# A change to a kernel

A Trainium2 kernel in raw Bass. Each change is traced through the code before it is run; then its result is given, and at the end why.

## The inputs

From the reference program:

~~~python
D_MODEL = 1024
BATCH = 1
SEQ = 512
DEPTH = 2
N_MIXERS = 2
SSD_EXPAND = 2
D_INNER = SSD_EXPAND * D_MODEL
HEAD_DIM = 64
N_SSD_HEADS = D_INNER // HEAD_DIM
N_SSD_GROUPS = 4
HEADS_PER_GROUP = N_SSD_HEADS // N_SSD_GROUPS
D_STATE = 128
SSD_CONV = 4
CHUNK = 128
D_XBC = D_INNER + 2 * N_SSD_GROUPS * D_STATE
D_IN_PROJ = D_INNER + D_XBC + N_SSD_HEADS
DT_MIN = 1e-3
DT_MAX = 1e-1
A_MIN = 1.0
A_MAX = 16.0
POOL_WINDOWS = (2, 4, 8, 16)
N_POOL_GROUPS = len(POOL_WINDOWS)
POOL_GROUP_DIM = D_MODEL // N_POOL_GROUPS
D_FF = 2816
FFN_CONV = 3
EPS = 1e-6
kernel_name = 'hybrid_ssd_pool_convffn_trunk'
~~~

The reference program's inputs, by name, type and shape:

~~~text
x: float32 [1, 512, 1024]
ssd_w_in: float32 [1, 1024, 5152]
ssd_conv_w: float32 [1, 4, 3072]
ssd_conv_b: float32 [1, 3072]
ssd_dt_bias: float32 [1, 32]
ssd_a_log: float32 [1, 32]
ssd_d: float32 [1, 32]
ssd_norm_w: float32 [1, 2048]
ssd_w_out: float32 [1, 2048, 1024]
pool_w: float32 [1, 4, 256, 256]
pool_scale: float32 [1, 1024]
ffn_w_up: float32 [2, 1024, 5632]
ffn_conv_w: float32 [2, 3, 5632]
ffn_conv_b: float32 [2, 5632]
ffn_w_down: float32 [2, 2816, 1024]
norm_mix_pre: float32 [2, 1024]
norm_mix_post: float32 [2, 1024]
norm_ffn_pre: float32 [2, 1024]
norm_ffn_post: float32 [2, 1024]
~~~

## The kernel

This version passes the check below. Parts that the changes do not touch are left out, as marked.

~~~python
from contextlib import ExitStack
import concourse.bass as bass
from concourse import mybir
F32 = mybir.dt.float32
F32R = mybir.dt.float32r
ALU = mybir.AluOpType
ACT = mybir.ActivationFunctionType
P = 128
EPS = 1e-6
POOL_WINDOWS = (2, 4, 8, 16)
EDGE = 16
def hybrid_trunk(nc, x, ssd_w_in, ssd_conv_w, ssd_conv_b, ssd_dt_bias, ssd_a_log, ssd_d, ssd_norm_w,
                 ssd_w_out, pool_w, pool_scale, ffn_w_up, ffn_conv_w, ffn_conv_b, ffn_w_down,
                 norm_mix_pre, norm_mix_post, norm_ffn_pre, norm_ffn_post, out):
    T, D = x.shape[1:]
    DB = D // P
    NCH = T // P
    HALF = T // 2
    D_INNER = ssd_w_out.shape[1]
    IB = D_INNER // P
    HEADS = ssd_a_log.shape[1]
    G = 4
    HPG = HEADS // G
    HD = D_INNER // HEADS
# ... lines 25 to 30 left out
    QPG = IB // G
    OFF = [(0, 1), (0, 2), (0, 3), (1, 2), (1, 3), (2, 3)]
    assert (T, DB, NCH, IB, HPG, HD, CB, FB) == (512, 8, 4, 16, 8, 64, 24, 22)
# ... lines 34 to 77 left out
            par_pieces.append(((row + done) // P, (row + done) % P, k, src[done:done + k, :]))
            done += k
    with ExitStack() as ctx:
        def sb(name, shape, dt=F32, scope=ctx):
            return scope.enter_context(nc.sbuf_tensor(name, shape, dt))
        def sem(name):
            return ctx.enter_context(nc.semaphore(name))
        bank = ctx.enter_context(nc.psum_tensor("bank", [P, 8, T], F32))
        xres = sb("xres", [P, NCH, D])
        h_hi = sb("h_hi", [P, DB, T], F32R)
        h_lo = sb("h_lo", [P, DB, T], F32R)
        raw = [sb(f"raw{s}", [P, SLAB]) for s in range(2)]
        w_hi = [sb(f"w_hi{s}", [P, SLAB], F32R) for s in range(2)]
        w_lo = [sb(f"w_lo{s}", [P, SLAB], F32R) for s in range(2)]
# ... lines 92 to 98 stand in the diff
        post_b = sb("post_b", [P, D])
        ss_f, rms_f, rr_f = (sb(n, [P, 4, NCH]) for n in ("ss_f", "rms_f", "rr_f"))
        ss_x, rms_x, rr_x = (sb(n, [P, 4, NCH]) for n in ("ss_x", "rms_x", "rr_x"))
        win_main = sb("win_main", [P, len(POOL_WINDOWS), P])
        win_edge = sb("win_edge", [P, len(POOL_WINDOWS), EDGE])
        win_carry = sb("win_carry", [P, len(POOL_WINDOWS), EDGE])
        KB = 256
        with ExitStack() as scope:
            par_rows = sb("par_rows", [P, PAR_TILES, P], scope=scope)
        mixer = ExitStack()
        xbc = sb("xbc", [P, CB, T], scope=mixer)
        with ExitStack() as scope:
            cb_diag = [sb(f"cb_diag{s}", [P, T], scope=scope) for s in range(2)]
            cb_off = [sb(f"cb_off{s}", [P, len(OFF), P], scope=scope) for s in range(2)]
            xdt = sb("xdt", [P, T], scope=scope)
            xde = sb("xde", [P, len(OFF), P], scope=scope)
            decay = sb("decay", [P, 2, 2, T], scope=scope)
            from_start = sb("from_start", [P, 2, T], scope=scope)
            gate = sb("gate", [P, T], scope=scope)
            sq = sb("sq", [P, T], scope=scope)
# ... lines 119 to 127 stand in the diff
            heads_in = sb("heads_in", [P, 3, HEADS], scope=scope)
            neg_a = sb("neg_a", [P, HEADS], scope=scope)
            d_pair = sb("d_pair", [P, IB], scope=scope)
        mixer.close()
        with ExitStack() as scope:
            sb("gap_y", [P, 32 * KB], scope=scope)
            y_hi = [sb(f"y_hi{s}", [P, 2, T], F32R, scope=scope) for s in range(2)]
            y_lo = [sb(f"y_lo{s}", [P, 2, T], F32R, scope=scope) for s in range(2)]
        with ExitStack() as scope:
            act_hi = sb("act_hi", [P, FB, T], F32R, scope=scope)
            act_lo = sb("act_lo", [P, FB, T], F32R, scope=scope)
        with ExitStack() as scope:
            sb("gap_w", [P, 8], scope=scope)
            wf_hi = [sb(f"wf_hi{s}", [P, SLAB], F32R, scope=scope) for s in range(2)]
            wf_lo = [sb(f"wf_lo{s}", [P, SLAB], F32R, scope=scope) for s in range(2)]
            sb("gap_f", [P, 16 * KB - 8], scope=scope)
            stage = sb("stage", [P, NCH, D], scope=scope)
# ... lines 145 to 147 left out
        with ExitStack() as scope:
            sb("gap_dt", [P, 64 * KB], scope=scope)
            wdt_raw = sb("wdt_raw", [P, DB, HEADS], scope=scope)
            wdt_hi = sb("wdt_hi", [P, DB, HEADS], F32R, scope=scope)
            wdt_lo = sb("wdt_lo", [P, DB, HEADS], F32R, scope=scope)
        ac_dram = nc.dram_tensor("ac_dram", (HEADS, T), F32, kind="Internal").ap()
        slab_in = [sem("slab_in0"), sem("slab_in1")]
        part_in, part_hi, part_lo = sem("part_in"), sem("part_hi"), sem("part_lo")
        hi_ready, lo_ready = sem("hi_ready"), sem("lo_ready")
        pool_scaled = sem("pool_scaled")
        blk_done, dt_mm, z_done = sem("blk_done"), sem("dt_mm"), sem("z_done")
        rows_used, f_done = sem("rows_used"), sem("f_done")
        consts, consts_step, win_ready = sem("consts"), sem("consts_step"), sem("win_ready")
        params_in, heads_loaded = sem("params_in"), sem("heads_loaded")
        par_T, par_ready = sem("par_T"), sem("par_ready")
        x_in = [sem(f"x_in{c}") for c in range(NCH)]
        pre_in, post_in, second_in = sem("pre_in"), sem("post_in"), sem("second_in")
        f_sq, f_rms, f_rr, t_ready, x_new = sem("f_sq"), sem("f_rms"), sem("f_rr"), sem("t_ready"), sem("x_new")
        x_sq, x_rms, x_rr, xn_ready = sem("x_sq"), sem("x_rms"), sem("x_rr"), sem("xn_ready")
        pre_spread, pre_kept, xn_half = sem("pre_spread"), sem("pre_kept"), sem("xn_half")
        tr_done, h_hi_ready, h_ready = sem("tr_done"), sem("h_hi_ready"), sem("h_ready")
        out_stored = sem("out_stored")
        half_done, half_sq, half_part, half_scaled, half_out = (sem("half_done"), sem("half_sq"), sem("half_part"),
                                                                sem("half_scaled"), sem("half_out"))
        wdt_in, wdt_hi_ready, wdt_ready = sem("wdt_in"), sem("wdt_hi_ready"), sem("wdt_ready")
        dt_feat_ready, dt_T = sem("dt_feat_ready"), sem("dt_T")
        dt_vec, dt_act, cum_ready, end_ready = sem("dt_vec"), sem("dt_act"), sem("cum_ready"), sem("end_ready")
        ac_rows_mm, ac_rows_ready, ac_stored = sem("ac_rows_mm"), sem("ac_rows_ready"), sem("ac_stored")
        rows_in, fs_in = [sem("rows_in0"), sem("rows_in1")], [sem("fs_in0"), sem("fs_in1")]
        conv_tap, conv_part, conv_done, conv_silu = sem("conv_tap"), sem("conv_part"), sem("conv_done"), sem("conv_silu")
        cb_mm, diag_ready, off_ready = sem("cb_mm"), sem("diag_ready"), sem("off_ready")
        x_tok_mm, xdt_ready, xde_ready = sem("x_tok_mm"), sem("xdt_ready"), sem("xde_ready")
        diff_ready, relu_ready, exp_ready, m_ready = sem("diff_ready"), sem("relu_ready"), sem("exp_ready"), sem("m_ready")
# ... lines 181 to 186 stand in the diff
        PRIMED = {
            "vector": [u_ready, act_ready],
        }
        def prime(eng, name):
            for s in PRIMED[name]:
                eng.sem_inc(s, 1)
        def col(name, i):
            c = ROWS[name] + i
            return par[:, c:c + 1] if isinstance(i, int) else par[:, bass.ds(c, 1)]
        def by_cols(tile):
            return tile[:].rearrange("p (k n) -> p k n", n=2 * P)
        def by_rows(tile):
            return tile[:].rearrange("p (k n) -> p k n", n=D)
        def by_group(tile):
            return tile[:].rearrange("p (g k n) -> p g k n", g=G, k=2)
# ... lines 202 to 214 left out
        def split_hi(act, n, i=0, freed=None):
            act.wait_ge(slab_in[n % 2], 16 * (n // 2 + 1) + 16 * i)
            if freed is not None:
                act.wait_ge(*freed)
            act.activation(w_parts(n, i)[0][:], raw[n % 2][:], ACT.Copy).then_inc(hi_ready, 1)
        def split_lo(dve, n, i=0):
            dve.wait_ge(hi_ready, n + 1 + 2 * i)
            hi, lo = w_parts(n, i)
            dve.tensor_tensor(lo[:], raw[n % 2][:], hi[:].bitcast(F32), ALU.subtract).then_inc(lo_ready, 1)
# ... lines 224 to 229 left out
        def first_part_hi(act):
            act.wait_ge(part_in, 16)
            act.activation(w_hi[0][:, FIRST_PART], raw[0][:, FIRST_PART], ACT.Copy).then_inc(part_hi, 1)
# ... lines 233 to 235 left out
        def first_part_lo(dve):
            dve.wait_ge(part_hi, 1)
            dve.tensor_tensor(w_lo[0][:, FIRST_PART], raw[0][:, FIRST_PART], w_hi[0][:, FIRST_PART].bitcast(F32),
                              ALU.subtract).then_inc(part_lo, 1)
        def last_part_lo(dve):
            dve.wait_ge(hi_ready, 1)
            dve.wait_ge(part_lo, 1)
            dve.tensor_tensor(w_lo[0][:, LAST_PART], raw[0][:, LAST_PART], w_hi[0][:, LAST_PART].bitcast(F32),
                              ALU.subtract).then_inc(lo_ready, 1)
# ... lines 245 to 248 left out
        def block_product(pe, dst, slot, j):
            wh, wl, c = by_cols(w_hi[slot]), by_cols(w_lo[slot]), slice(j * P, (j + 1) * P)
            for k in range(DB):
                mm = three_passes(pe, dst, wh[:, k, c], wl[:, k, c], h_hi[:, k, :], h_lo[:, k, :],
                                  k == 0, k == DB - 1)
            return mm
# ... lines 255 to 263 left out
        LAST = NCH - 1
        HALVES = [slice(0, T), slice(T, 2 * T)]
# ... lines 266 to 320 left out
        def scale_dve(dve, v, c, pre, pre_ready):
# ... lines 322 to 331 left out
            for j, done in enumerate((xn_half, xn_ready)):
                half = slice(j * T, (j + 1) * T)
# ... lines 334 to 336 left out
        PAR_BANK, IDLE_BANK, PRE_BANK = 3, 0, 2
        def feature_bank(v, c, j):
            return (4 + 2 * (c % 2) if v == 0 else 2 * c) + j
        def transposes_pe(pe, v, c):
# ... lines 341 to 345 left out
            for j in range(2):
                if halved:
                    pe.wait_ge(*((xn_half, HALVED.index((v, c)) + 1) if j == 0 else (xn_ready, 4 * v + c + 1)))
                for q in range(4):
                    mm = pe.transpose(bank[:, feature_bank(v, c, j), cs(q)], stage[:, c, cs(4 * j + q)], ident[:])
                mm.then_inc(tr_done, 1)
        def features_act(act, v, c):
            for j in range(2):
                act.wait_ge(tr_done, 8 * v + 2 * c + j + 1)
                act.activation(h_hi[:, 4 * j:4 * j + 4, cs(c)], chunked(bank[:, feature_bank(v, c, j), :]),
                               ACT.Copy).then_inc(h_hi_ready, 1)
        def features_dve(dve, v, c):
            for j in range(2):
                dve.wait_ge(h_hi_ready, 8 * v + 2 * c + j + 1)
                dve.tensor_tensor(h_lo[:, 4 * j:4 * j + 4, cs(c)], chunked(bank[:, feature_bank(v, c, j), :]),
                                  h_hi[:, 4 * j:4 * j + 4, cs(c)].bitcast(F32), ALU.subtract).then_inc(h_ready, 1)
        def keep_busy_pe(pe, n):
            for _ in range(n):
                pe.transpose(bank[:, IDLE_BANK, 0:P], ident[:], ident[:])
# ... lines 365 to 371 stand in the diff
        def keep_pre_act(act):
            act.wait_ge(xn_ready, 2)
            act.activation(pre_b[:, :], pre_view(), ACT.Copy).then_inc(pre_kept, 1)
        def first_scale_dve(dve):
            dve.wait_ge(x_rms, 1)
            dve.reciprocal(rr_x[:, 0, 0:1], rms_x[:, 0, 0:1]).then_inc(x_rr, 1)
            dve.wait_ge(x_rr, 1)
            for j, done in enumerate((xn_half, xn_ready)):
                dve.wait_ge(pre_spread, j + 1)
                dve.scalar_tensor_tensor(stage[:, 0, j * T:(j + 1) * T], xres[:, 0, j * T:(j + 1) * T],
                                         rr_x[:, 0, 0:1], bank[:, PRE_BANK + j, :], ALU.mult,
                                         ALU.mult).then_inc(done, 1)
        def params_pe(pe):
            pe.wait_ge(params_in, 16 * len(par_pieces))
            pe.wait_ge(pre_kept, 1)
            for t in range(PAR_TILES):
                mm = pe.transpose(bank[:, PAR_BANK, cs(t)], par_rows[:, t, :], ident[:])
            mm.then_inc(par_T, 1)
        def first_slab_hi(pe, n, part):
            if n == 0 and part == 0:
                pe.wait_ge(part_hi, 1)
            elif n == 0 or part == 0:
                pe.wait_ge(hi_ready, n + 1)
        def first_slab_lo(pe, n, part):
            if n == 0 and part == 0:
                pe.wait_ge(part_lo, 1)
            elif n == 0 or part == 0:
                pe.wait_ge(lo_ready, n + 1)
        def first_blocks_pe(pe, v, slabs, between):
            for half in range(2):
                ts, seen = slice(half * HALF, (half + 1) * HALF), 8 * v + 4 * half + 2
                for s in range(2):
                    wh, wl = (by_cols(t) for t in w_parts(slabs + s))
                    for turn, (w, x) in enumerate(((wh, h_hi), (wh, h_lo), (wl, h_hi))):
                        for part in range(2):
                            if half == 0 and turn == 0:
                                first_slab_hi(pe, slabs + s, part)
                            if half == 0 and turn == 2:
                                first_slab_lo(pe, slabs + s, part)
                            if s == 0 and turn == 0:
                                pe.wait_ge(h_hi_ready, seen + part + 1)
                            if s == 0 and turn == 1:
                                pe.wait_ge(h_ready, seen + part + 1)
                            for j in range(2):
                                if half == 0 and s == 0 and turn == 0 and part == 0 and v:
                                    pe.wait_ge(h_ready, 8 * v + j + 1)
                                if half == 0 and s == 1 and turn == 0 and part == 0 and v == 0 and j == 1:
                                    pe.wait_ge(par_ready, 1)
                                for k in range(4 * part, 4 * part + 4):
                                    mm = pe.matmul(bank[:, 2 * s + j, ts], w[:, k, j * P:(j + 1) * P], x[:, k, ts],
                                                   start=turn == 0 and k == 0, stop=turn == 2 and k == DB - 1)
                                if half == 1 and turn == 2 and part == 1:
                                    mm.then_inc(blk_done, 1)
# ... lines 425 to 428 left out
        def other_taps(dve, count, part, slot, source, weights):
            dve.wait_ge(conv_tap, count + 1)
            n = len(weights)
            for j, w in enumerate(weights):
                back = j + 1
                if j:
                    dve.wait_ge(conv_part, part + j)
                dve.scalar_tensor_tensor(tmp[:, slot, back:], bank[:, source, 0:T - back], w,
# ... lines 437 to 466 left out
        def small(ap):
            return ap.rearrange("p (c h) -> p c h", h=HEADS)
        DT_STEPS = 16
        def dt_feat_act(act):
            act.wait_ge(dt_mm, 1)
            act.activation(sq[0:HEADS, :], bank[0:HEADS, 7, :], ACT.Copy).then_inc(dt_feat_ready, 1)
        def dt_chain_act(act):
# ... lines 474 to 476 left out
            act.activation(e_dt[:], v_dt[:], ACT.Abs).then_inc(dt_act, 1)
            act.wait_ge(dt_act, 2)
            act.activation(e_dt[:], e_dt[:], ACT.Exp, scale=-1.0).then_inc(dt_act, 1)
            act.wait_ge(dt_vec, 2)
            act.activation(l_dt[:], u_dt[:], ACT.Ln).then_inc(dt_act, 1)
        def ac_rows_act(act):
            act.wait_ge(ac_rows_mm, 1)
            act.activation(gate[0:HEADS, :], bank[0:HEADS, 7, :], ACT.Copy).then_inc(ac_rows_ready, 1)
        def dt_decays_act(act):
            act.wait_ge(cum_ready, 1)
            act.activation(a_cum[:], small(bank[:, 2, 0:NCH * HEADS]), ACT.Copy).then_inc(dt_act, 1)
            act.activation(chunk_decay[:], small(bank[:, 3, 0:NCH * HEADS]), ACT.Exp).then_inc(dt_act, 1)
            act.wait_ge(dt_vec, DT_STEPS)
            act.activation(to_end[:], to_end[:], ACT.Exp).then_inc(dt_act, 1)
        def dt_chain_dve(dve):
            n = [0]
            def step(ins):
                n[0] += 1
                ins.then_inc(dt_vec, 1)
                dve.wait_ge(dt_vec, n[0])
            def over_chunks(row):
                return row.unsqueeze(1).to_broadcast([P, NCH, HEADS])
            dve.wait_ge(heads_loaded, 48)
            dve.wait_ge(dt_T, 1)
            step(dve.tensor_tensor(v_dt[:], small(bank[:, 7, 0:NCH * HEADS]), over_chunks(heads_in[:, 0, :]),
                                   ALU.add))
            dve.wait_ge(dt_act, 3)
            step(dve.tensor_scalar(u_dt[:], e_dt[:], 1.0, None, ALU.add))
            step(dve.tensor_scalar(d_dt[:], u_dt[:], -1.0, None, ALU.add))
            step(dve.tensor_scalar(z_dt[:], d_dt[:], 0.0, None, ALU.is_equal))
            step(dve.tensor_tensor(d_dt[:], d_dt[:], z_dt[:], ALU.add))
            step(dve.reciprocal(d_dt[:], d_dt[:]))
            step(dve.tensor_tensor(d_dt[:], d_dt[:], e_dt[:], ALU.mult))
            dve.wait_ge(dt_act, 4)
            step(dve.tensor_tensor(l_dt[:], l_dt[:], z_dt[:], ALU.add))
            step(dve.tensor_tensor(d_dt[:], d_dt[:], l_dt[:], ALU.mult))
            step(dve.tensor_scalar(v_dt[:], v_dt[:], 0.0, None, ALU.max))
            step(dve.tensor_tensor(dt[:], v_dt[:], d_dt[:], ALU.add))
            step(dve.tensor_scalar(neg_a[:, :], neg_a[:, :], -1.0, None, ALU.mult))
            step(dve.tensor_tensor(a_dt[:], dt[:], over_chunks(neg_a[:, :]), ALU.mult))
            pairs = heads_in[:, 2, :].rearrange("p (j h) -> p j h", h=2)
            step(dve.tensor_copy(d_pair[0:HD, :], pairs[0:HD, :, 0]))
            step(dve.tensor_copy(d_pair[HD:P, :], pairs[HD:P, :, 1]))
            assert n[0] == DT_STEPS - 1
        def dt_to_end_dve(dve):
            dve.wait_ge(dt_act, 6)
            dve.tensor_tensor(to_end[:], small(bank[:, 3, 0:NCH * HEADS]), a_cum[:],
                              ALU.subtract).then_inc(dt_vec, 1)
# ... lines 525 to 533 left out
        def dt_split_act(act):
            act.wait_ge(wdt_in, 16)
            act.activation(wdt_hi[:], wdt_raw[:], ACT.Copy).then_inc(wdt_hi_ready, 1)
        def dt_split_dve(dve):
            dve.wait_ge(wdt_hi_ready, 1)
            dve.tensor_tensor(wdt_lo[:], wdt_raw[:], wdt_hi[:].bitcast(F32), ALU.subtract).then_inc(wdt_ready, 1)
        def dt_product_pe(pe):
            pe.wait_ge(wdt_ready, 1)
            for k in range(DB):
                mm = three_passes(pe, bank[0:HEADS, 7, :], wdt_hi[:, k, :], wdt_lo[:, k, :], h_hi[:, k, :],
                                  h_lo[:, k, :], k == 0, k == DB - 1)
            mm.then_inc(dt_mm, 1)
        def dt_transpose_pe(pe):
            pe.wait_ge(dt_feat_ready, 1)
            for c in range(NCH):
                mm = pe.transpose(bank[:, 7, c * HEADS:(c + 1) * HEADS], sq[0:HEADS, cs(c)], ident[0:HEADS, 0:HEADS])
            mm.then_inc(dt_T, 1)
        def dt_sums_pe(pe):
            pe.wait_ge(dt_vec, 13)
            for c in range(NCH):
                mm = pe.matmul(bank[0:HEADS, 7, cs(c)], a_dt[:, c, :], upper[:], start=True, stop=True)
            mm.then_inc(ac_rows_mm, 1)
# ... lines 556 to 562 stand in the diff
        SUM_BANK = [0, 0, 0, 2]
        def decay_load(sp, p):
            if p >= 2:
                sp.wait_ge(yd_mm, p - 1)
            sp.dma_start(decay[:, p % 2, :, :], ac_dram[2 * p:2 * p + 2, :].rearrange("h t -> (h t)").unsqueeze(
                0).to_broadcast([P, 2 * T]).rearrange("p (h t) -> p h t", t=T)).then_inc(rows_in[p % 2], 16)
        def start_load(sp, p):
            if p >= 2:
                sp.wait_ge(y_step, 3 * (p - 2) + 1)
            for h in range(2):
                sp.dma_start(from_start[h * HD:(h + 1) * HD, p % 2, :],
                             ac_dram[2 * p + h:2 * p + h + 1, :].to_broadcast([HD, T])).then_inc(fs_in[p % 2], 16)
        def by_head(ap):
            return ap.rearrange("p (h d) -> p h d", d=HD)
        def cb_pe(pe, g):
# ... lines 578 to 581 left out
            else:
                pe.wait_ge(conv_silu, X0)
                pe.wait_ge(diag_ready, 3 * g)
                pe.wait_ge(off_ready, 3 * g)
            if g >= 2:
                pe.wait_ge(grms_ready, g - 1)
            for c in range(NCH):
                n = T - c * P
                mm = pe.matmul(bank[:, CB_BANK[c], CB_AT[c]:CB_AT[c] + n], xbc[:, IB + g, cs(c)],
                               xbc[:, IB + G + g, c * P:T], start=True, stop=True)
            mm.then_inc(cb_mm, 1)
        def off_act(act, g):
            act.wait_ge(cb_mm, g + 1)
            if g >= 2:
                act.wait_ge(yo_mm, QPG * (g - 1))
            off = cb_off[g % 2]
            for j, (i, b, n) in enumerate(((0, 0, 3), (3, 2, 2), (5, 3, 1))):
                act.wait_ge(diag_ready, 3 * g + j + 1)
                act.activation(off[:, i:i + n, :], chunked(bank[:, b, P:P + n * P]), ACT.Copy).then_inc(off_ready, 1)
        def diag_dve(dve, g):
            dve.wait_ge(cb_mm, g + 1)
            diag = chunked(cb_diag[g % 2][:, :])
            dve.tensor_tensor(diag[:, 0, :], bank[:, 0, 0:P], upper[:], ALU.mult).then_inc(diag_ready, 1)
            dve.tensor_tensor(diag[:, 1, :], bank[:, 2, 0:P], upper[:], ALU.mult).then_inc(diag_ready, 1)
            dve.tensor_tensor(diag[:, 2:4, :], chunked(bank[:, 3, :])[:, 0:3:2, :],
                              upper[:].unsqueeze(1).to_broadcast([P, 2, P]), ALU.mult).then_inc(diag_ready, 1)
        def x_tok_pe(pe, p):
            pe.wait_ge(conv_silu, X0 + p + 1)
            if p:
                pe.wait_ge(xdt_ready, p)
                pe.wait_ge(xde_ready, 3 * p)
            for c in range(NCH):
                mm = pe.transpose(bank[:, TOK_BANK, cs(c)], xbc[:, p, cs(c)], ident[:])
            mm.then_inc(x_tok_mm, 1)
        def z_pe(pe, p):
            n = S_Z + 2 * (p // 2)
            if p % 2 == 0:
                pe.wait_ge(lo_ready, n + 1)
            if p:
                pe.wait_ge(gate_ready, p)
# ... lines 622 to 643 stand in the diff
                pe.wait_ge(off_ready, 3 * (p // QPG + 1))
            if p:
                pe.wait_ge(y_step, 3 * (p - 1) + 1)
            for c in range(1, NCH):
                froms = [i for i, (a, b) in enumerate(OFF) if b == c]
                for i in froms:
                    mm = pe.matmul(bank[:, YO_BANK, cs(c)], xde[:, i, :], cb_off[p // QPG % 2][:, i, :],
                                   start=i == froms[0], stop=i == froms[-1])
            mm.then_inc(yo_mm, 1)
            pe.wait_ge(xdt_ready, p + 1)
            pe.wait_ge(m_ready, p + 1)
            if p:
                pe.wait_ge(y_step, 3 * (p - 1) + 2)
            for c in range(NCH):
                for h in range(2):
                    mm = pe.matmul(bank[h * HD:(h + 1) * HD, YD_BANK, cs(c)],
                                   xdt[:, c * P + h * HD:c * P + (h + 1) * HD], decay[:, p % 2, h, cs(c)],
                                   start=True, stop=True)
            mm.then_inc(yd_mm, 1)
        def scan_pe(pe, k):
# ... lines 664 to 667 left out
            if k % QPG == 0 and k:
                sums_pe(pe, k // QPG - 1)
# ... lines 670 to 672 left out
            elif k + 2 == IB:
# ... lines 674 to 676 left out
                pe.wait_ge(grms_ready, G - 1)
                out_chunk(pe, 0, 0)
            if k % QPG == 2 and k < IB - QPG:
                cb_pe(pe, k // QPG + 1)
# ... lines 681 to 696 left out
        def square_act(act, p):
            act.wait_ge(y_done, p + 1)
            if p % QPG == 0:
                if p:
                    act.wait_ge(sum_mm, p // QPG)
                act.activation(sq_sum[:, :], xbc[:, p, :], ACT.Square).then_inc(ysq_ready, 1)
            else:
                if p > 1:
                    act.wait_ge(ysq_added, squares_added(p))
                act.activation(sq[:, :], xbc[:, p, :], ACT.Square).then_inc(ysq_ready, 1)
        def add_squares_pool(pool, p):
            pool.wait_ge(ysq_ready, p + 1)
            if squares_added(p):
                pool.wait_ge(ysq_added, squares_added(p))
            pool.tensor_tensor(sq_sum[:, :], sq_sum[:, :], sq[:, :], ALU.add).then_inc(ysq_added, 1)
        def rms_act(act, g):
            act.wait_ge(sum_mm, g + 1)
            act.wait_ge(yn_ready, QPG * g)
            act.activation(group_scale[:, :], bank[:, SUM_BANK[g], :], ACT.Sqrt, bias=eps[:, 0:1],
                           scale=1.0 / (D_INNER // G)).then_inc(grms_ready, 1)
        def y_hi_act(act, s):
            act.wait_ge(yn_ready, 2 * s + 2)
            if s >= 2:
                act.wait_ge(rows_used, s - 1)
            else:
                act.wait_ge(cb_mm, G)
            act.activation(y_hi[s % 2][:, :, :], xbc[:, 2 * s:2 * s + 2, :], ACT.Copy).then_inc(y_hi_ready, 1)
        def scan_act(act, k):
            n = S_X + 2 + k
            if k and k + 1 < IB:
                tap_act(act, X0 + k + 1)
            if k:
                square_act(act, k - 1)
            if k % 2 == 0:
# ... lines 731 to 736 stand in the diff
            if k % QPG == 1 and k > QPG:
                rms_act(act, k // QPG - 1)
            if k + 1 < IB:
                decay_act(act, k + 1)
            if k % QPG == QPG - 1 and k < IB - 1:
                off_act(act, k // QPG + 1)
            if k == IB - 3:
                y_hi_act(act, 0)
            if k == IB - 2:
                y_hi_act(act, 1)
            if k == IB - 1:
                square_act(act, k)
        def diff_dve(dve, p):
            dve.wait_ge(rows_in[p % 2], 16 * (p // 2 + 1))
            rows = decay[:, p % 2, :, :].rearrange("p h (c l) -> p h c l", l=P)
            a_s = a_cum[:, :, 2 * p:2 * p + 2].rearrange("p c h -> p h c")
            dve.tensor_tensor(rows, a_s.unsqueeze(3).to_broadcast([P, 2, NCH, P]), rows,
                              ALU.subtract).then_inc(diff_ready, 1)
        def mask_dve(dve, p):
            g = p // QPG
            dve.wait_ge(exp_ready, p + 1)
            dve.wait_ge(diag_ready, 3 * (g + 1))
            dve.tensor_tensor(decay[:, p % 2, :, :], decay[:, p % 2, :, :],
                              cb_diag[g % 2][:, :].unsqueeze(1).to_broadcast([P, 2, T]), ALU.mult).then_inc(m_ready, 1)
        def x_dt_dve(dve, p):
# ... lines 762 to 766 left out
            dve.tensor_tensor(xdt[:, :].rearrange("p (c h d) -> p c h d", h=2, d=HD), tok,
                              dt[:, :, heads].unsqueeze(3).to_broadcast([P, NCH, 2, HD]),
# ... lines 769 to 792 left out
        def grr_dve(dve, g, chunks):
            dve.wait_ge(grms_ready, g + 1)
            for c in chunks:
                ins = dve.reciprocal(group_scale[:, cs(c)], group_scale[:, cs(c)])
                if c == NCH - 1:
                    ins.then_inc(gs_ready, 1)
        def norm_dve(dve, p):
            dve.wait_ge(gs_ready, p // QPG + 1)
            dve.wait_ge(ysq_ready, p + 1)
            dve.scalar_tensor_tensor(xbc[:, p, :], xbc[:, p, :], col("ssd_norm", p), group_scale[:, :], ALU.mult,
                                     ALU.mult).then_inc(yn_ready, 1)
        def y_lo_dve(dve, s):
            dve.wait_ge(y_hi_ready, s + 1)
            dve.tensor_tensor(y_lo[s % 2][:, :, :], xbc[:, 2 * s:2 * s + 2, :], y_hi[s % 2][:, :, :].bitcast(F32),
                              ALU.subtract).then_inc(y_ready, 1)
        def scan_dve(dve, k):
            n, q, g = S_X + 2 + k, k % QPG, k // QPG
            if k and k + 1 < IB:
                taps_dve(dve, X0 + k + 1)
            if k % 2 == 0:
                split_lo(dve, n)
            if k + 1 < IB:
                diff_dve(dve, k + 1)
            if q == 2 and 0 < g < G - 1:
# ... lines 817 to 822 stand in the diff
            y_dve(dve, k)
            if k + 1 < IB:
                x_dt_dve(dve, k + 1)
                mask_dve(dve, k + 1)
            else:
                split_lo(dve, n)
            if q == 1 and 0 < g < G - 1:
                grr_dve(dve, g - 1, [0, 1])
            if k == IB - 2:
                grr_dve(dve, G - 2, [0, 1])
            for p in range(2 * QPG):
                if k == [QPG * (p // QPG) + 6, QPG * (p // QPG) + 7, QPG * (p // QPG) + 8, QPG * (p // QPG) + 8][p % QPG]:
                    norm_dve(dve, p)
            if k == IB - 3:
                y_lo_dve(dve, 0)
            if k == IB - 2:
                y_lo_dve(dve, 1)
        def rows_chunk(pe, n, xs, c, first=False, last=False, between=None):
            wh, wl = (by_rows(t) for t in w_parts(n))
            for k, (xh, xl) in enumerate(xs):
                for x, w, start, stop in ((xh, wh, first and k == 0, False), (xh, wl, False, False),
                                          (xl, wh, False, last and k == 1)):
                    for j in range(2):
                        mm = pe.matmul(bank[:, 2 * c + j, :], x[:, cs(c)], w[:, k, j * T:(j + 1) * T],
                                       start=start, stop=stop)
                if between is not None and k == 0:
                    between()
            return mm
        def first_rows(pe, n, xs, banks_read):
            for c in range(NCH):
                if c == 2:
                    pe.wait_ge(*banks_read)
                mm = rows_chunk(pe, n, xs, c, first=True)
            mm.then_inc(rows_used, 1)
        def next_rows(pe, n, xs):
            for c in range(NCH):
                mm = rows_chunk(pe, n, xs, c)
            mm.then_inc(rows_used, 1)
        def rows_by_half(pe, n, xs, c):
            wh, wl = (by_rows(t) for t in w_parts(n))
            for j in range(2):
                ts = HALVES[j]
                for k, (xh, xl) in enumerate(xs):
                    pe.matmul(bank[:, 2 * c + j, :], xh[:, cs(c)], wh[:, k, ts], start=False, stop=False)
                    pe.matmul(bank[:, 2 * c + j, :], xh[:, cs(c)], wl[:, k, ts], start=False, stop=False)
                    mm = pe.matmul(bank[:, 2 * c + j, :], xl[:, cs(c)], wh[:, k, ts], start=False, stop=k == 1)
                mm.then_inc(half_done if j == 0 else f_done, 1)
        def last_rows(pe, n, xs, ready, chunk0=None, chunk1=None, halved=False):
# ... lines 871 to 877 left out
            rows_chunk(pe, n + 1, xs[1], 2, last=True).then_inc(f_done, 1)
            if chunk0 is not None:
                chunk0()
            rows_chunk(pe, n, xs[0], 3)
            if halved:
                rows_by_half(pe, n + 1, xs[1], 3)
            else:
                rows_chunk(pe, n + 1, xs[1], 3, last=True, between=chunk1).then_inc(f_done, 1)
        def out_xs(s):
            return [(y_hi[s % 2][:, k, :], y_lo[s % 2][:, k, :]) for k in range(2)]
        def out_chunk(pe, s, c):
            return rows_chunk(pe, S_OUT + s, out_xs(s), c, first=s == 0)
        def out_open_pe(pe):
            pe.wait_ge(gate_ready, IB)
# ... lines 892 to 901 stand in the diff
            out_chunk(pe, 1, 3)
            out_chunk(pe, 1, 1).then_inc(rows_used, 1)
        def out_pe(pe):
            for s in range(2, OUT_SLABS - 1):
                pe.wait_ge(lo_ready, S_OUT + s + 1)
                pe.wait_ge(y_ready, s + 1)
                if s < OUT_SLABS - 2:
                    next_rows(pe, S_OUT + s, out_xs(s))
                else:
                    last_rows(pe, S_OUT + s, [out_xs(s), out_xs(s + 1)], (y_ready, OUT_SLABS),
                              lambda: transposes_pe(pe, 1, 0), lambda: transposes_pe(pe, 1, 1))
        def down_xs(s):
            return [(act_hi[:, 2 * s + k, :], act_lo[:, 2 * s + k, :]) for k in range(2)]
        def down_pe(pe, l, chunk0=None, chunk1=None):
# ... lines 916 to 938 left out
        def up_act(act, l, i):
# ... lines 940 to 958 left out
            for j in range(2):
                act.wait_ge(u_ready, 1 + FB * l + j + 1 + 2 * i)
                act.activation(act_hi[:, bass.ds(2 * i + j, 1), :].rearrange("p a l -> p (a l)"),
                               tmp[:, 2 + j, :], ACT.Copy).then_inc(act_hi_ready, 1)
        def up_dve(dve, l, i):
# ... lines 964 to 975 left out
            for j in range(2):
                blk = bass.ds(2 * i + j, 1)
                dve.wait_ge(act_hi_ready, FB * l + j + 1 + 2 * i)
                dve.tensor_tensor(act_lo[:, blk, :].rearrange("p a l -> p (a l)"), tmp[:, 2 + j, :],
                                  act_hi[:, blk, :].rearrange("p a l -> p (a l)").bitcast(F32),
                                  ALU.subtract).then_inc(act_ready, 1)
        def down_freed(l, s):
            return (blk_done, CB + 2 * FB * l + 2 * FB) if s == 1 else (rows_used, 6 + 9 * l + s - 1)
        def pool_mix_pe(pe, c):
# ... lines 985 to 987 left out
            for j in range(2):
                for q in range(4):
                    b, at = 4 * j + q, q * P
                    w = b // 2
                    if c == 0:
                        mm = pe.matmul(bank[:, j, at:at + P], stage[:, 0, cs(b)], win_main[:, w, :],
                                       start=True, stop=True)
                    else:
                        pe.matmul(bank[:, 2 * c + j, at:at + P], stage[:, c, cs(b)], win_main[:, w, :],
                                  start=True, stop=False)
                        mm = pe.matmul(bank[:, 2 * c + j, at:at + EDGE], stage[:, c - 1, cs(b)], win_carry[:, w, :],
                                       start=False, stop=True)
                mm.then_inc(tr_done, 1)
        def pool_group_pe(pe, c):
# ... lines 1002 to 1005 left out
            for w in range(G):
                dst = bank[:, 2 * c + w // 2, (w % 2) * HALF:(w % 2 + 1) * HALF]
                for k in range(2):
# ... lines 1009 to 1011 left out
                    mm = pe.matmul(dst, xl, wh[:, w, k, :], start=False, stop=k == 1)
            mm.then_inc(f_done, 1)
        def pool_weights_dve(dve):
# ... lines 1015 to 1017 left out
            scale = pool_scale_b[:, :].rearrange("p (g n) -> p g n", g=G).unsqueeze(2).to_broadcast([P, G, 2, HALF])
# ... lines 1019 to 1028 left out
        def _(sp):
# ... lines 1030 to 1039 left out
            for j, src in enumerate((ssd_dt_bias, ssd_a_log, ssd_d)):
                sp.dma_start(heads_in[:, j, :], src[0:1, :].to_broadcast([P, HEADS])).then_inc(heads_loaded, 16)
# ... lines 1042 to 1045 left out
            sp.dma_start(pre_b[:, :], row_of(norm_ffn_pre, 0)).then_inc(pre_in, 16)
# ... lines 1047 to 1055 left out
            sp.dma_start(ac_dram, gate[0:HEADS, :]).then_inc(ac_stored, 16)
# ... lines 1057 to 1072 left out
            for l in range(2):
# ... lines 1074 to 1077 left out
                if l == 0:
# ... lines 1079 to 1081 left out
                    sp.dma_start(pre_b[:, :], row_of(norm_mix_pre, 1)).then_inc(pre_in, 16)
# ... lines 1083 to 1098 left out
                sp.dma_start(out_chunks[c], xres[:, c, :]).then_inc(out_stored, 16)
            for h in range(2):
                sp.wait_ge(half_out, h + 1)
                sp.dma_start(out_chunks[LAST][:, HALVES[h]], xres[:, LAST, HALVES[h]]).then_inc(out_stored, 16)
            sp.wait_ge(out_stored, 16 * (LAST + 2))
        @block.gpsimd
        def _(pool):
            n = [0]
            def step(ins):
                n[0] += 1
                ins.then_inc(consts_step, 1)
                pool.wait_ge(consts_step, n[0])
            pool.memset(par_rows[:, PAR_TILES - 1, :], 0.0).then_inc(consts, 1)
            pool.memset(eps[:], EPS).then_inc(consts, 1)
            step(pool.memset(ident[:], 0.0))
# ... lines 1114 to 1120 stand in the diff
                step(pool.memset(win_main[:, g, :], 1.0 / w))
                step(pool.memset(win_edge[:, g, :], 1.0 / w))
                step(pool.memset(win_carry[:, g, :], 1.0 / w))
                for t in range(w - 1):
                    step(pool.memset(win_main[:, g, t:t + 1], 1.0 / (t + 1)))
                for tile, n_t in ((win_main, P), (win_edge, EDGE)):
                    step(pool.affine_select(out=tile[:, g, :], in_=tile[:, g, :], compare_op=ALU.is_ge, fill=0.0,
                                            base=0, pattern=[[1, n_t]], channel_multiplier=-1))
                    step(pool.affine_select(out=tile[:, g, :], in_=tile[:, g, :], compare_op=ALU.is_ge, fill=0.0,
                                            base=w - 1, pattern=[[-1, n_t]], channel_multiplier=1))
                    step(pool.tensor_tensor(tile[:, g, :], tile[:, g, :], ident[:, 0:n_t], ALU.subtract))
# ... lines 1132 to 1138 stand in the diff
            pool.tensor_copy(win_main[:, :, 0:EDGE], win_edge[:, :, :]).then_inc(win_ready, 1)
        @block.tensor
        def _(pe):
            pe.wait_ge(consts, 4)
            keep_busy_pe(pe, 4)
            spread_pre_pe(pe)
            keep_busy_pe(pe, 4)
            transposes_pe(pe, 0, 0)
            transposes_pe(pe, 0, 1)
            keep_busy_pe(pe, 4)
            first_blocks_pe(pe, 0, S_BC, {(0, 1): [lambda: params_pe(pe)], (0, 2): [lambda: transposes_pe(pe, 0, 2)],
                                          (1, 1): [lambda: transposes_pe(pe, 0, 3)]})
            dt_product_pe(pe)
            for n in range(4, X0):
# ... lines 1153 to 1189 left out
        def _(act):
            act.dma_start(pre_b[0:1, :], norm_mix_pre[0:1, :]).then_inc(pre_in, 16)
# ... lines 1192 to 1222 left out
            split_hi(act, S_X, 0, (blk_done, 6))
            ac_rows_act(act)
            dt_decays_act(act)
            silu_act(act, 5)
            tap_act(act, 6)
            silu_act(act, 6)
            tap_act(act, 7)
            split_hi(act, S_Z, 0, (blk_done, X0))
            silu_act(act, 7)
            off_act(act, 0)
            tap_act(act, X0)
            relu_act(act, 0)
            silu_act(act, X0)
            tap_act(act, X0 + 1)
# ... lines 1237 to 1242 stand in the diff
                split_hi(act, S_OUT + s, 0, (rows_used, s - 1))
            split_hi(act, S_UP[0], 0, (y_ready, OUT_SLABS))
            f_stats_act(act, 0, 0)
            f_stats_act(act, 0, 1)
            x_stats_act(act, 1, 0)
            split_hi(act, S_UP[0] + 1, 0)
            x_stats_act(act, 1, 1)
            f_stats_act(act, 0, 2)
            features_act(act, 1, 0)
            features_act(act, 1, 1)
            f_stats_act(act, 0, 3)
            x_stats_act(act, 1, 2)
            split_hi(act, S_UP[0] + 2, 0, (f_done, 4))
            x_stats_act(act, 1, 3)
# ... lines 1257 to 1304 left out
        def _(dve):
# ... lines 1306 to 1316 left out
            scale_dve(dve, 0, 2, pre_b, (pre_kept, 1))
# ... lines 1318 to 1320 left out
            scale_dve(dve, 0, 3, pre_b, (pre_kept, 1))
# ... lines 1322 to 1330 left out
            taps_dve(dve, 4)
            dt_chain_dve(dve)
            taps_dve(dve, 5)
            split_lo(dve, S_X)
            dt_to_end_dve(dve)
            end_factors_dve(dve)
            taps_dve(dve, 6)
            taps_dve(dve, 7)
            split_lo(dve, S_Z)
            diag_dve(dve, 0)
            diff_dve(dve, 0)
            taps_dve(dve, X0)
            x_dt_dve(dve, 0)
            taps_dve(dve, X0 + 1)
            mask_dve(dve, 0)
# ... lines 1346 to 1351 stand in the diff
                y_lo_dve(dve, s)
                split_lo(dve, S_OUT + s)
                if s == 2:
                    grr_dve(dve, G - 1, [0, 1])
                if s == 3:
                    grr_dve(dve, G - 1, [2, 3])
                    for p in range(IB - QPG, IB):
                        norm_dve(dve, p)
            split_lo(dve, S_UP[0])
            renew_dve(dve, 0, 0, post_b, mix_post0)
            post_norm_dve(dve, 0, 1, post_b, mix_post0)
            scale_dve(dve, 1, 0, pre_b, ffn_pre0)
            residual_dve(dve, 0, 1)
            split_lo(dve, S_UP[0] + 1)
            scale_dve(dve, 1, 1, pre_b, ffn_pre0)
# ... lines 1367 to 1371 left out
            scale_dve(dve, 1, 2, pre_b, ffn_pre0)
            residual_dve(dve, 0, 3)
            scale_dve(dve, 1, 3, pre_b, ffn_pre0)
# ... lines 1375 to 1388 left out
            scale_dve(dve, 2, 0, pre_b, mix_pre1)
            residual_dve(dve, 1, 1)
            split_lo(dve, S_UP[1])
            scale_dve(dve, 2, 1, pre_b, mix_pre1)
            renew_dve(dve, 1, 2, post_b, ffn_post0)
            features_dve(dve, 2, 0)
            scale_dve(dve, 2, 2, pre_b, mix_pre1)
            renew_dve(dve, 1, 3, post_b, ffn_post0)
            features_dve(dve, 2, 1)
            scale_dve(dve, 2, 3, pre_b, mix_pre1)
# ... lines 1399 to 1440 left out
~~~

## The check

Each version is built for the chip and then run in the instruction-level simulator with its race detector on. The run must end, and the outputs must be finite and agree with the reference within bounds. A version can fail by a data race, a semaphore race, a deadlock, NaN or inf, wrong values, a read of memory that it has not written, or a refusal by the build. The simulator fills memory that was never written with NaN and refuses most reads of bytes that still belong to an earlier tile.

## Change 1, to the kernel above

~~~diff
--- before.py
+++ after.py
@@ -92,7 +92,7 @@
         par = sb("par", [P, PAR_TILES * P])
         ident = sb("ident", [P, P])
         upper = sb("upper", [P, P])
-        ones = sb("ones", [P, P])
+        ones = sb("ones", [P, P], F32R)
         eps = sb("eps", [P, 32])
         tmp = sb("tmp", [P, 4, T])
         pre_b = sb("pre_b", [P, D])
@@ -119,9 +119,10 @@
             group_scale = sb("group_scale", [P, T], scope=scope)
             SM = [P, NCH, HEADS]
             with ExitStack() as softplus:
-                v_dt, e_dt, u_dt, d_dt = (sb(n, SM, scope=softplus) for n in ("v_dt", "e_dt", "u_dt", "d_dt"))
+                v_dt, e_dt, u_dt, d_dt, l_dt, z_dt = (sb(n, SM, scope=softplus) for n in
+                                                      ("v_dt", "e_dt", "u_dt", "d_dt", "l_dt", "z_dt"))
             sq_sum = sb("sq_sum", [P, T], scope=scope)
-            l_dt, z_dt = (sb(n, SM, scope=scope) for n in ("l_dt", "z_dt"))
+            sum_hi = sb("sum_hi", [P, T], F32R, scope=scope)
             dt, a_dt, a_cum, to_end, chunk_decay = (sb(n, SM, scope=scope) for n in
                                                     ("dt", "a_dt", "a_cum", "to_end", "chunk_decay"))
             end_dt = sb("end_dt", [P, len(OFF), HEADS], scope=scope)
@@ -181,6 +182,7 @@
         fs_ready, yo_mm, yd_mm, gate_ready = sem("fs_ready"), sem("yo_mm"), sem("yd_mm"), sem("gate_ready")
         y_step, y_done = sem("y_step"), sem("y_done")
         ysq_ready, ysq_added, sum_mm = sem("ysq_ready"), sem("ysq_added"), sem("sum_mm")
+        sum_hi_ready, sum_ready = sem("sum_hi_ready"), sem("sum_ready")
         grms_ready, gs_ready = sem("grms_ready"), sem("gs_ready")
         yn_ready, y_hi_ready, y_ready = sem("yn_ready"), sem("y_hi_ready"), sem("y_ready")
         gate_silu, u_ready, act_hi_ready, act_ready = sem("gate_silu"), sem("u_ready"), sem("act_hi_ready"), sem("act_ready")
@@ -365,7 +367,7 @@
         def spread_pre_pe(pe):
             pe.wait_ge(pre_in, 16)
             for j in range(2):
-                pe.matmul(bank[:, PRE_BANK + j, :], ones[0:1, :], pre_b[0:1, j * T:(j + 1) * T], start=True,
+                pe.matmul(bank[:, PRE_BANK + j, :], ones[0:1, :].bitcast(F32), pre_b[0:1, j * T:(j + 1) * T], start=True,
                           stop=True).then_inc(pre_spread, 1)
         def pre_view():
             return bank[:, PRE_BANK:PRE_BANK + 2, :].rearrange("p b n -> p (b n)")
@@ -556,7 +558,7 @@
             pe.wait_ge(conv_done, 4)
             rhs = a_dt[:].rearrange("p c h -> p (c h)")
             pe.matmul(bank[:, 2, 0:NCH * HEADS], upper[:], rhs, start=True, stop=True)
-            pe.matmul(bank[:, 3, 0:NCH * HEADS], ones[:], rhs, start=True, stop=True).then_inc(cum_ready, 1)
+            pe.matmul(bank[:, 3, 0:NCH * HEADS], ones[:].bitcast(F32), rhs, start=True, stop=True).then_inc(cum_ready, 1)
         X_BANK, Z_BANK, TOK_BANK, YO_BANK, YD_BANK = 1, 4, 5, 6, 7
         CB_BANK = [0, 2, 3, 3]
         CB_AT = [0, 0, 0, 2 * P]
@@ -622,22 +624,21 @@
             block_product(pe, bank[:, Z_BANK, :], n % 2, p % 2).then_inc(z_done, 1)
         def squares_added(p):
             return (QPG - 1) * (p // QPG) + max(p % QPG - 1, 0)
+        def sum_hi_act(act, g):
+            act.wait_ge(ysq_added, squares_added(QPG * (g + 1)))
+            act.activation(sum_hi[:, :], sq_sum[:, :], ACT.Copy).then_inc(sum_hi_ready, 1)
+        def sum_lo_dve(dve, g):
+            dve.wait_ge(sum_hi_ready, g + 1)
+            dve.tensor_tensor(sq_sum[:, :].bitcast(F32R), sq_sum[:, :], sum_hi[:, :].bitcast(F32),
+                              ALU.subtract).then_inc(sum_ready, 1)
         def sums_pe(pe, g):
-            p = QPG * g + QPG - 1
+            pe.wait_ge(sum_ready, g + 1)
+            pe.wait_ge(off_ready, 3 * min(g + 2, G))
             if g < G - 1:
-                pe.wait_ge(ysq_added, squares_added(p + 1))
                 pe.wait_ge(diag_ready, 3 * (g + 2))
-                pe.wait_ge(off_ready, 3 * (g + 2))
-                parts = [sq_sum]
-            else:
-                pe.wait_ge(ysq_added, squares_added(p))
-                pe.wait_ge(ysq_ready, p + 1)
-                pe.wait_ge(off_ready, 3 * G)
-                parts = [sq_sum, sq]
-            for part in parts:
-                mm = pe.matmul(bank[:, SUM_BANK[g], :], ones[:], part[:, :], start=part is parts[0],
-                               stop=part is parts[-1])
-            mm.then_inc(sum_mm, 1)
+            pe.matmul(bank[:, SUM_BANK[g], :], ones[:], sum_hi[:, :], start=True, stop=False)
+            pe.matmul(bank[:, SUM_BANK[g], :], ones[:], sq_sum[:, :].bitcast(F32R), start=False,
+                      stop=True).then_inc(sum_mm, 1)
         def y_pe(pe, p):
             pe.wait_ge(xde_ready, 3 * (p + 1))
             if p % QPG == 0:
@@ -731,6 +732,8 @@
                 split_hi(act, n, 0, (blk_done, X0 + k + 2))
             if k + 1 < IB:
                 silu_act(act, X0 + k + 1)
+            if k % QPG == 0 and k:
+                sum_hi_act(act, k // QPG - 1)
             gate_act(act, k)
             if k % 2 == 1:
                 split_hi(act, n, 0, (z_done, k + 1))
@@ -817,6 +820,8 @@
                 grr_dve(dve, g - 1, [2, 3])
             if q == QPG - 1 and k < IB - 1:
                 diag_dve(dve, g + 1)
+            if k % QPG == 0 and k:
+                sum_lo_dve(dve, g - 1)
             y_off_dve(dve, k)
             if k % 2 == 1 and k + 1 < IB:
                 split_lo(dve, n)
@@ -892,10 +897,10 @@
             out_chunk(pe, 0, 2)
             pe.wait_ge(y_step, 3 * IB - 1)
             out_chunk(pe, 0, 3)
-            sums_pe(pe, G - 1)
             pe.wait_ge(lo_ready, S_OUT + 2)
             pe.wait_ge(y_ready, 2)
             out_chunk(pe, 1, 0)
+            sums_pe(pe, G - 1)
             out_chunk(pe, 1, 2)
             pe.wait_ge(grms_ready, G)
             out_chunk(pe, 0, 1).then_inc(rows_used, 1)
@@ -1114,7 +1119,7 @@
             pool.affine_select(out=ident[:], in_=ident[:], compare_op=ALU.not_equal, fill=1.0, base=0,
                                pattern=[[-1, P]], channel_multiplier=1).then_inc(consts, 1)
             step(pool.memset(ones[:], 1.0))
-            pool.affine_select(out=upper[:], in_=ones[:], compare_op=ALU.is_ge, fill=0.0, base=0,
+            pool.affine_select(out=upper[:], in_=ones[:].bitcast(F32), compare_op=ALU.is_ge, fill=0.0, base=0,
                                pattern=[[1, P]], channel_multiplier=-1).then_inc(consts, 1)
             pool.wait_ge(consts, 4)
             for g, w in enumerate(POOL_WINDOWS):
@@ -1132,7 +1137,7 @@
                 step(pool.affine_select(out=win_carry[:, g, :], in_=win_carry[:, g, :], compare_op=ALU.is_ge,
                                         fill=0.0, base=-(P + 1 - w), pattern=[[-1, EDGE]], channel_multiplier=1))
             pool.sem_inc(win_ready, 1)
-            for p in range(IB - 1):
+            for p in range(IB):
                 if p % QPG:
                     add_squares_pool(pool, p)
             pool.wait_ge(tr_done, 8 * 2 + 2)
@@ -1237,6 +1242,7 @@
             decay_exp_act(act, 0)
             for k in range(IB):
                 scan_act(act, k)
+            sum_hi_act(act, G - 1)
             rms_act(act, G - 1)
             for s in range(2, OUT_SLABS):
                 y_hi_act(act, s)
@@ -1346,6 +1352,7 @@
             for k in range(IB):
                 scan_dve(dve, k)
             grr_dve(dve, G - 2, [2, 3])
+            sum_lo_dve(dve, G - 1)
             for p in range(2 * QPG, 3 * QPG):
                 norm_dve(dve, p)
             for s in range(2, OUT_SLABS):
~~~

### Trace

1. The diff, in order.
- `ones` becomes F32R, same 512 bytes per partition.
- `l_dt`, `z_dt` move into the `softplus` scope. `sum_hi` [P, T] F32R is added after `sq_sum`.
- Semaphores `sum_hi_ready` and `sum_ready` are added.
- Two matmuls and one `affine_select` read `ones` through `.bitcast(F32)`.
- `sums_pe` is rewritten: `sum_hi_act` (ACT), `sum_lo_dve` (DVE, in place on `sq_sum`), then two F32R matmuls into `SUM_BANK[g]` (banks 0, 0, 0, 2).
- The calls are placed in `scan_act`, `scan_dve` and after both scan loops. The last `sums_pe` moves behind `out_chunk(pe, 1, 0)`.
- The Pool loop runs to `IB` instead of `IB - 1`.

2. Space is near the limit, so bytes per partition are added.
- xres 16384, h pair 32768, raw and w slabs (SLAB = 8*256 = 2048 floats) 49152: 98304.
- par at most 2048, since its transposes fit one bank; ident, upper, ones 1536; eps 128; tmp 8192; pre_b and post_b 8192: 20096.
- Statistics 384, windows 2560. The base is 121344.
- Scan part: xbc 49152, cb_diag 4096, cb_off 6144, xdt 2048, xde 3072, decay 8192, from_start 4096, gate, sq and group_scale 6144: 82944.
- sq_sum and sum_hi 4096, five SM tiles 2560, end_dt 768, heads_in 384, neg_a 128, d_pair 64: 90944.

The total is 212288. The Trainium skill's SBUF page gives about 208 KiB usable, 212992. It fits with some 500 bytes left, if no unseen line adds a permanent tile.

3. Is an overlay broken? `softplus` now covers 6*512 = 3072 bytes from 82944. `sq_sum` covers v, e, u, d; `sum_hi` (84992 to 87040) covers l and z, then 1024 bytes no softplus tile holds. The last `l_dt` read is `step(dve.tensor_tensor(d_dt[:], d_dt[:], l_dt[:], ALU.mult))`, within the first 15 counts of `dt_vec`. ACT passes `act.wait_ge(dt_vec, DT_STEPS)` before the scan and so before `sum_hi` is written. `dt` starts at 87040, after `sum_hi`, and shares nothing with softplus. `heads_in` starts at 90368, above the end of `act_lo` at 90112. The printed overlays stay sound. Lines 145 to 147 are left out.

4. `ones`. `step(pool.memset(ones[:], 1.0))` writes it as F32R and waits on `consts_step` before `affine_select` reads the same bytes. PE waits `consts` 4 before `spread_pre_pe`, and the Pool chain puts the memset before that. 1.0 is exact in any rounding, so the F32 views are right too. Is a Pool memset with an F32R output accepted by the build? The Trainium skill does not say; the type is 4 bytes and the operand is in SBUF. This remains a residual risk.

5. Operand types of the sum matmuls: `ones[:]`, `sum_hi[:, :]` and `sq_sum[:, :].bitcast(F32R)` are all F32R with N = 512, one bank. `sum_hi` is written as F32R by ACT, and the low part is written through an F32R view by DVE, so both operands have rounded writers. `sum_lo_dve` reads and writes identical addresses element by element, hence no shifted overlap. Numerically hi plus lo reproduces the fp32 sum nearly exactly, and the ones factor loses nothing.

6. Counts for g = 0. `squares_added(4)` = 3. Pool adds p = 1, 2, 3 give 3. In `scan_act(4)`, `square_act(3)` makes `ysq_ready` 4, Pool adds p = 3, then `sum_hi_act(0)` reads a finished `sq_sum`. `sum_lo_dve(0)` waits `sum_hi_ready` 1, so ACT's read precedes its overwrite. PE waits `sum_ready` 1. At k = 5, `square_act(4)` waits `sum_mm` 1 before rewriting `sq_sum`. At k = 8, `sum_hi_act(1)` waits count 6 and overwrites `sum_hi`; ACT already passed `sum_mm` 1 at k = 5. For g = 2, k = 12, count 9, the same holds through `sum_mm` 2 at k = 9.

7. The last group. `squares_added(16)` = 12, and `for p in range(IB)` makes p = 15 add: it waits `ysq_ready` 16 and `ysq_added` 11. Old `sums_pe(3)` read `sq` directly; now the Pool add consumes it. `square_act(15)` waits 11, so `sq` is free after the p = 14 add. `sum_hi_act(3)` comes after the scan, behind `sum_mm` 3 at k = 13. The increments of each of these semaphores come from one engine, so no wait can be met by a different producer.

8. Deadlock around k = 4? PE now waits for DVE inside `scan_dve(4)`. Before `sum_lo_dve(0)`, DVE runs taps X0+5, a `split_lo` and `diff_dve(5)`. ACT's `split_hi` needs `blk_done` X0+6. The old `sums_pe(0)` waited for the square that ACT issues behind `tap_act(X0 + 5)`, whose own wait is unprinted; that tap reads the same X block. `diff_dve(5)` needs `rows_in`, behind `yd_mm` 4. That is `y_pe(3)`, already needed by `y_done` 4 for `square_act(3)`.

DVE's preceding `x_dt_dve(4)` needs `x_tok_mm` 5. Whether `x_tok_pe(4)` comes before `sums_pe(0)` on PE lies in lines left out (664 to 667, 681 to 696). DVE issues that step in trip 3, which suggests PE issues it by then, but no printed line closes it. `gate_act(4)` after `sum_hi_act` does not hold back any printed wait of `sum_lo_dve(0)`.

9. Deadlock at the end? PE runs `out_chunk(pe, 1, 0)` first, needing `lo_ready` S_OUT+2 and `y_ready` 2. The second comes from `y_lo_dve(1)` at k = 14, the first from the `else` `split_lo` at k = 15, whose ACT half needs `z_done` 16. None needs `sum_mm` 4. Then `sum_ready` 4 comes from DVE after `grr_dve(dve, G - 2, [2, 3])`, which needs `grms_ready` 3 from k = 13. `rms_act(3)` needs `sum_mm` 4 and `yn_ready` 12; DVE's p = 8..11 norms follow `sum_lo_dve(3)` and need `gs_ready` 3 and `ysq_ready` 9 to 12, which is met by then. It closes without a cycle.

10. PSUM. For g = 0, `diag_ready` 6 and `off_ready` 6 hold at k = 3, so the bank 0 reads are over. `cb_pe(2)` at k = 6 waits `grms_ready` 1, from k = 5. For g = 3 bank 2 is freed by `off_ready` 12; `off_act(3)` itself waited `diag_ready` 12, so the dropped diag wait is covered. Moving `out_chunk(pe, 1, 0)` ahead touches banks 0 and 1 only; chunk 1 in banks 2 and 3 still waits `grms_ready` G. `start=True` then `start=False` form an unbroken group in one bank.

11. Weighing. No printed line yields a race, stale read or wrong value. The riskiest new access is DVE's in-place write of `sq_sum`, closed by `dve.wait_ge(sum_hi_ready, g + 1)` before it, `pe.wait_ge(sum_ready, g + 1)` after it, and `act.wait_ge(sum_mm, p // QPG)` before reuse. Residual risks are the unseen order in `scan_pe`, the thin space margin and the F32R memset. A pass is the forecast.

Verdict before the run: it passes the check (chance of passing: 76 in 100).

### Result

The version was refused by the build.

~~~text
AssertionError: memset: ap has dtype dt.float32r, which MEMSET cannot write (the compiler back end fails NEFF generation with NCC_IXCG864, an ISA check); memset a float32 bitcast of the access pattern instead, ap.bitcast(dt.float32), which fills it with the constant's float32 bits (a float32r matmul truncates the low 12 mantissa bits of whatever the tile holds)
  line 1446, in kernel: hybrid_trunk(nc, *args)
  line 1109, in hybrid_trunk: @block.gpsimd
  line 1121, in _: step(pool.memset(ones[:], 1.0))
~~~

## Trying a fix

The message refuses `step(pool.memset(ones[:], 1.0))`, line 1121 of its listing: the output access pattern has dtype float32r, which MEMSET cannot write. The change set this off with `ones = sb("ones", [P, P], F32R)`, since `ones[:]` carries the tile's type. Step 4 of the trace raised exactly this question and left it open as a risk. The readers that need fp32 were given `.bitcast(F32)`, but this writer was not. A repair can write the same bytes through a float32 view and keep the tile F32R for the two matmuls in `sums_pe`. Patching the memset does that; returning the tile to F32 would undo the change's declaration. The other printed memsets write `par_rows`, `eps`, `ident` and the window tiles, none of which has been made F32R.

~~~diff
--- before.py
+++ after.py
@@ -1119,5 +1119,5 @@
             pool.affine_select(out=ident[:], in_=ident[:], compare_op=ALU.not_equal, fill=1.0, base=0,
                                pattern=[[-1, P]], channel_multiplier=1).then_inc(consts, 1)
-            step(pool.memset(ones[:], 1.0))
+            step(pool.memset(ones[:].bitcast(F32), 1.0))
             pool.affine_select(out=upper[:], in_=ones[:].bitcast(F32), compare_op=ALU.is_ge, fill=0.0, base=0,
                                pattern=[[1, P]], channel_multiplier=-1).then_inc(consts, 1)
~~~

The memset now has a float32 output, which the message itself asks for. The bits of 1.0 have an empty mantissa, so truncating the low 12 bits in the float32r matmuls loses nothing. Bytes, semaphore counts and order stay the same. The refusal came during tracing, so later faults may have been hidden, such as one from the unprinted order in `scan_pe` around k = 4. That order shows no fault in printed lines, so a pass is likelier. Chance of passing: 80 in 100.

The patched version was refused by the build.

~~~text
DOES NOT COMPILE: [INTERNAL_ERROR] [NCC_INLA001] Unhandled exception with message: === BIR verification failed ===
Reason: Instruction output is consumed by FP32r matmult I-1375 but is not rounded to FP32r
Instruction: I-499
Opcode: TensorTensor
Instruction Source: (TensorTensor: I-499)Source Kernel "kernel:"File "kernel.py",line 712
Output index: 0
Argument AP:
Access Pattern: [[512,128],[1,512]]
Offset: 0
Memory Location: {sq_sum}@SB<0,220800>(128x2048)#Internal DebugInfo: <sq_sum||[128, 512]>
[cut]
~~~

### A second try, on top of the first

The memset refusal is gone; a fault it hid now shows. The printed text, cut at its end, says that matmul I-1375 consumes as FP32r an output that TensorTensor I-499, line 712, wrote to `sq_sum` unrounded. Counting lines, 712 is the fp32 add in `add_squares_pool`. DVE later overwrites the whole tile through `sq_sum[:, :].bitcast(F32R)`, yet the add is still held against the matmul, so the refusal likely goes by tile. `square_act` writes `sq_sum` in fp32 too. Step 5 looked only at the last writer. The low part needs a tile written only as F32R, but rounding the adds would lose the sum, and step 2 leaves some 500 bytes where 2048 are needed. The bytes of `sq` are free from the group's last add until ACT passes `sum_mm`, so an F32R tile can overlay them.

~~~diff
--- before.py
+++ after.py
@@ -116,4 +116,6 @@
             from_start = sb("from_start", [P, 2, T], scope=scope)
             gate = sb("gate", [P, T], scope=scope)
+            with ExitStack() as low:
+                sum_lo = sb("sum_lo", [P, T], F32R, scope=low)
             sq = sb("sq", [P, T], scope=scope)
             group_scale = sb("group_scale", [P, T], scope=scope)
@@ -630,5 +632,5 @@
         def sum_lo_dve(dve, g):
             dve.wait_ge(sum_hi_ready, g + 1)
-            dve.tensor_tensor(sq_sum[:, :].bitcast(F32R), sq_sum[:, :], sum_hi[:, :].bitcast(F32),
+            dve.tensor_tensor(sum_lo[:, :], sq_sum[:, :], sum_hi[:, :].bitcast(F32),
                               ALU.subtract).then_inc(sum_ready, 1)
         def sums_pe(pe, g):
@@ -638,5 +640,5 @@
                 pe.wait_ge(diag_ready, 3 * (g + 2))
             pe.matmul(bank[:, SUM_BANK[g], :], ones[:], sum_hi[:, :], start=True, stop=False)
-            pe.matmul(bank[:, SUM_BANK[g], :], ones[:], sq_sum[:, :].bitcast(F32R), start=False,
+            pe.matmul(bank[:, SUM_BANK[g], :], ones[:], sum_lo[:, :], start=False,
                       stop=True).then_inc(sum_mm, 1)
         def y_pe(pe, p):
~~~

`sum_lo` has one writer, in F32R, and takes no extra space. `sum_hi_ready` follows the last Pool read of `sq`; ACT waits `sum_mm` in `square_act(4g+4)` before `square_act(4g+5)` rewrites those bytes, and after the last group no square follows. The overlay copies the `softplus` pattern. What remains is the fp32 memset of `ones`, whose tile also feeds an FP32r matmul, and the unprinted order in `scan_pe`. A pass is likelier than not. Chance of passing: 78 in 100.

The patched version passed the check.

The patched version passed the check; it was not run on a chip. The run bears out both the float32 memset of `ones` and the overlay of `sum_lo` on `sq`, whose three edits were tested only together. The two patches together cure both refusals and add no wait and no space. Before the second one the matmul already read the F32R output of the DVE subtraction, behind `sum_ready`, so that patch changes where the low part lies and not its value; it meets the verifier's rule. The high and low split of the sum and the F32R matmuls stay. That the refusal goes by tile remains a reading of the message. The second try's claim that the bytes of `sq` are free in that window also rests on left-out lines, such as 681 to 696 and 769 to 792; for those only the passing run speaks.

## Why change 1 failed

Two build rules decide the case, and both come from the messages. A memset may not output float32r. It turns on the dtype of the access pattern; the value 1.0 and the element size play no part. As the second message is read here, a tile that a float32r matmul reads may not have an fp32 `tensor_tensor` among its writers, even where a later instruction overwrites the whole tile through an F32R view.

Before the change neither rule applied: `ones` and `sq_sum` were F32 tiles, and `sums_pe` multiplied them as F32.

The memset of `ones` through a float32 view passes, although the float32r matmuls read that tile. The second rule is thus not shown to hold for every fp32 writer. `sum_hi` already kept it, with one writer in F32R, and `sum_lo` now does the same.

On a chip. The build refuses this version, so no program exists and nothing reaches a chip.

The trace in hindsight. Step 4 quoted the right line, `step(pool.memset(ones[:], 1.0))`, and asked whether a Pool memset may write F32R. It then noted only that "the type is 4 bytes and the operand is in SBUF" and left the matter as a residual risk, which step 11 carried into a pass. The question was about dtype, so element size and memory could not settle it. The step's statement that the memset "writes it as F32R" is false, since the build refuses that write.

Step 5 dismissed the second fault: it concluded that "both operands have rounded writers". For `sq_sum` that holds of the DVE subtraction only; the Pool add and ACT's square write the same tile in fp32.

The printed code gave hints, though not the rules. The other F32R tiles whose writers are printed, such as `h_hi`, `w_lo` and `y_hi`, are written as F32R by `act.activation` or `dve.tensor_tensor`. The diff also put `.bitcast(F32)` on the `affine_select` one line below the memset, but not on the memset.

Step 10 speaks of a "dropped diag wait" for g = 3, but the old `sums_pe` had no such wait for the last group either. The cover it names, `off_act(3)` behind `diag_ready` 12, is there.

The sums in step 2 hold on recount, and the patched version, which takes no extra space, was built.

To carry over. When a tile's dtype is changed to float32r, or a float32r matmul is made to read it through a view, list every instruction that writes it as well as those that read it. Check that each writer may output that dtype; a memset may not, and can fill the tile through a float32 view instead. Check also that no earlier writer, such as an fp32 `tensor_tensor`, leaves an unrounded result in the tile; if one does and has to stay fp32, give the rounded value a tile of its own.
